# A change to a kernel

A Trainium2 kernel in raw Bass. Each change is traced through the code before it is run; then its result is given, and at the end why.

## The inputs

From the reference program:

~~~python
D_MODEL = 1024
BATCH = 1
SEQ = 1024
DEPTH = 1
DEC_BATCH = 1
DEC_SEQ = 32
PAST_LEN = 256
CHUNK = 64
A_HEADS = 8
A_DK = 128
A_DV = 128
A_WIDTH = A_HEADS * A_DK
POOL_WINDOWS = (2, 4, 8, 16)
POOL_GROUPS = 4
POOL_GDIM = 128
B_WIDTH = POOL_GROUPS * POOL_GDIM
POOL_BUF = max(POOL_WINDOWS) - 1
D_FF = 2816
PLE_DIM = 256
IN_WIDTH = 4 * A_WIDTH + B_WIDTH + 2 * D_MODEL
IN_SPLITS = (A_WIDTH, 2 * A_WIDTH, 3 * A_WIDTH, 4 * A_WIDTH,
             4 * A_WIDTH + B_WIDTH, 4 * A_WIDTH + B_WIDTH + D_MODEL)
N_NORMS = 8
EPS = 1e-6
kernel_name = 'hgrn2_pool_macaron_streaming_step'
_drawn_inputs = setup_inputs
def setup_inputs(seed: int = 0) -> dict:
    key = jax.random.key(seed)
    ks = jax.random.split(key, 24)
    def nrm(k, shape, scale):
        return jax.random.normal(k, shape, jnp.float32) * scale
    return {
        'x_prompt': nrm(ks[0], (BATCH, SEQ, D_MODEL), 1.0),
        'x_sample': nrm(ks[1], (DEC_BATCH, DEC_SEQ, D_MODEL), 1.0),
        'p_prompt': nrm(ks[2], (DEPTH, BATCH, SEQ, PLE_DIM), 1.0),
        'p_sample': nrm(ks[3], (DEPTH, DEC_BATCH, DEC_SEQ, PLE_DIM), 1.0),
        'state_hgrn': nrm(ks[4], (DEPTH, DEC_BATCH, A_HEADS, A_DK, A_DV), 0.5),
        'state_pool': nrm(ks[5], (DEPTH, DEC_BATCH, POOL_BUF, B_WIDTH), 1.0),
        'norm_gains': 1.0 + nrm(ks[6], (DEPTH, N_NORMS, D_MODEL), 0.02),
        'lb_logits': nrm(ks[7], (DEPTH + 1, A_WIDTH), 0.1),
        'w_ffn1_gu': nrm(ks[8], (DEPTH, D_MODEL, 2 * D_FF), D_MODEL ** -0.5),
        'w_ffn1_down': nrm(ks[9], (DEPTH, D_FF, D_MODEL), D_FF ** -0.5),
        'w_in': nrm(ks[10], (DEPTH, D_MODEL, IN_WIDTH), D_MODEL ** -0.5),
        'a_gnorm': 1.0 + nrm(ks[11], (DEPTH, A_DV), 0.02),
        'w_a_up': nrm(ks[12], (DEPTH, A_WIDTH, D_MODEL), A_WIDTH ** -0.5),
        'w_pool': nrm(ks[13], (DEPTH, POOL_GROUPS, POOL_GDIM, POOL_GDIM), POOL_GDIM ** -0.5),
        'pool_scale': 1.0 + nrm(ks[14], (DEPTH, B_WIDTH), 0.1),
        'w_b_up': nrm(ks[15], (DEPTH, B_WIDTH, D_MODEL), B_WIDTH ** -0.5),
        'w_out': nrm(ks[16], (DEPTH, D_MODEL, D_MODEL), D_MODEL ** -0.5),
        'w_ffn2_gu': nrm(ks[17], (DEPTH, D_MODEL, 2 * D_FF), D_MODEL ** -0.5),
        'w_ffn2_down': nrm(ks[18], (DEPTH, D_FF, D_MODEL), D_FF ** -0.5),
        'w_ple_proj': nrm(ks[19], (DEPTH, PLE_DIM, D_MODEL), PLE_DIM ** -0.5),
        'w_ple_gate': nrm(ks[20], (DEPTH, D_MODEL, D_MODEL), D_MODEL ** -0.5),
    }
def setup_inputs(seed=0):
    import zlib
    import numpy as np
    out = dict(_drawn_inputs(seed))
    spreads = {}
    factors = {}
    for name, (base, spread) in spreads.items():
        noise = np.random.default_rng([zlib.crc32(name.encode()), seed]).standard_normal(out[name].shape)
        drawn = base * np.exp(spread * noise) if base else spread * noise
        out[name] = __import__('jax').numpy.asarray(drawn.astype(out[name].dtype))
    for name, factor in factors.items():
        out[name] = (out[name] * factor).astype(out[name].dtype)
    return out
~~~

## The kernel

This version passes the check below. Parts that the changes do not touch are left out, as marked.

~~~python
from contextlib import ExitStack
import concourse.bass as bass
from concourse import mybir
ALU = mybir.AluOpType
ACT = mybir.ActivationFunctionType
F32 = mybir.dt.float32
F16 = mybir.dt.float16
BF16 = mybir.dt.bfloat16
U8 = mybir.dt.uint8
AX_X = mybir.AxisListType.X
P = 128
D_MODEL, SEQ, DEC_SEQ, D_FF = 1024, 1024, 32, 2816
# ... lines 13 to 17 left out
KF = D_FF // P
# ... lines 19 to 23 left out
C = 64
NC = (T + C - 1) // C
TP = NC * C
PT = SEQ // C
# ... lines 28 to 65 left out
HG_PIECES = (["vT"] * 3 + ["kT"] * 3 + ["L32"] * 2 + ["L16"] * 2 + ["D16"] * 2
             + ["P"] * 5 + ["OT"] * 3 + ["O"] * 4)
HG_LAST = (["vT"] * 3 + ["OT"] * 3 + ["kT"] * 3 + ["L32"] * 2 + ["L16"] * 2 + ["D16"] * 2
           + ["P"] * 5 + ["O"] * 4)
POOL_ORDER = (3, 2, 0, 1)
HEAD_UNITS = ((4, 5, 2, 3), (2, 3, -4, -3), (6, 7, 4, 5), (-4, -3, -2, -1))
TOK_TILES = [(0, 4), (4, 7), (7, 9)]
# ... lines 73 to 95 left out
def y_tiles(q):
    tiles, m0 = [], 0
    for name in Y_STAGES[q]:
# ... lines 99 to 104 left out
        for i, kind in enumerate(s["kinds"]):
            tiles += [(name, i, pos, m0 + t // step, g)
                      for pos, (t, g) in enumerate(jobs_of(name, kind)) if t % step == step - 1]
# ... lines 108 to 126 left out
GATE_BUFS = 4
# ... lines 128 to 130 left out
def y_adds(q, m, g):
    tiles = [(m2, g2) for _, _, _, m2, g2 in y_tiles(q)]
    before = tiles[:tiles.index((m, g)) + 1]
    return q * (KD - 1) * G + sum(m2 > 0 for m2, _ in before)
# ... lines 135 to 139 left out
class Plan:
    def __init__(self):
        uses = [0] * 8
# ... lines 143 to 190 left out
    def unit(self, name, i, u, kind=None):
# ... lines 192 to 223 left out
    def piece(self, head, kind, r):
        if isinstance(head, int) and head == HEADS:
            return 5 + r, HEADS * (len(HG_PIECES) // 4) + (self.hg_base[5 + r] - 1)
        order = HG_LAST if isinstance(head, int) and head == HEADS - 1 else HG_PIECES
        n = order.index(kind) + r
        b = 4 + n % 4
        left_out = b > 4 and not (isinstance(head, int) and head == 0 and kind != "O")
        return b, head * (len(HG_PIECES) // 4) + (self.hg_base[b] + n // 4 - left_out)
# ... lines 232 to 236 left out
        kind = s["kinds"][i] if isinstance(i, int) else "M"
# ... lines 238 to 241 left out
        b, uses = self.job(name, i, jobs_of(name, kind).index((t, G - 1)))
# ... lines 243 to 273 left out
    def inc(self, ins, k=1):
# ... lines 275 to 288 left out
def build(nc, xT, pT, weights, cols, lbT, consts, masks, inv_count, state_in, pool_in,
          out_x, out_states, out_pools):
    plan = Plan()
    with ExitStack() as ctx:
        def sb(name, shape, dt):
            return ctx.enter_context(nc.sbuf_tensor(name, shape, dt))
        def sem(name):
            return ctx.enter_context(nc.semaphore(name))
        ops = sb("ops", [P, 2, PRODUCTS, KH, 2 * N], F16)
        hid = sb("hid", [P, KF, G, 2 * N], F16)
# ... lines 299 to 311 left out
        bank = [ctx.enter_context(nc.psum_tensor(f"bank{b}", [P, 512], F32)) for b in range(8)]
# ... lines 313 to 317 left out
        spill = nc.dram_tensor("spill", (4, P, 2, FOLDS, 2 * N), F16, kind="Internal").ap()
# ... lines 319 to 359 left out
        def square_buf(q, n):
            return bank[LAST_BANKS + n % 2][:, 0:N] if q in (0, 2) else pair_buf[:, n % 2, :]
# ... lines 362 to 364 left out
        def rinv(c):
            return bank[norm_bank(c)][:, 0:N]
# ... lines 367 to 425 left out
        vtok = area[:, 10 * TP:10 * TP + 9 * P]
        ktok = area[:, 10 * TP + 9 * P:10 * TP + 18 * P]
# ... lines 428 to 433 left out
        osq = ktok
        R0 = area[:, 10 * TP + 18 * P + TP:10 * TP + 18 * P + TP + 512]
        def orow(head, j):
            if j == 8:
                return work[0:C, 18 * P + 4 * N:19 * P + 4 * N]
# ... lines 439 to 447 left out
        mask_raw = u1[:, 0:3 * C]
# ... lines 449 to 468 left out
        bank_full = [sem(f"bank_full{b}") for b in range(8)]
        bank_read = [sem(f"bank_read{b}") for b in range(8)]
# ... lines 471 to 474 left out
        x_loaded = [[sem(f"x_loaded{g}_{n}") for n in range(SQUARE_PARTS)] for g in range(G)]
# ... lines 476 to 539 left out
        def load_x(eng, g):
            for n, (ks, x) in enumerate(xhalves(0, g)):
# ... lines 542 to 552 left out
        def freed_sem(b):
            return {None: unit_used, "sums": wsum_ready, "ready": unit_ready, "scaled": scaled}[b] if b not in range(8) else bank_full[b]
        @block.sync
        def _(sp):
# ... lines 557 to 593 left out
            def load_folds(name, f, j, k):
                b, uses = plan.product(name, DOWN_PAIRS * j - 1, k, 1) if j else plan.product(
                    UPS[f][1], STAGES[UPS[f][1]]["pairs"] - 1, k, 1)
                sp.wait_ge(bank_full[b], uses + 1)
# ... lines 598 to 601 left out
            for name in ORDER:
# ... lines 603 to 669 left out
                for q in (0, 2):
                    if name == Y_STAGES[q][1]:
                        pairs = Y_STAGES[q][0]
                        for k in (2, 3, 4):
                            b, uses = plan.product(pairs, STAGES[pairs]["pairs"] - 1, k, 1)
                            sp.wait_ge(bank_full[b], uses + 1)
# ... lines 676 to 680 left out
            for g in range(G):
                for n, ks in enumerate(parts_of(UPDATE_PARTS[3])):
# ... lines 683 to 686 left out
        def _(pool):
# ... lines 688 to 732 left out
            def pads():
                last = "ffn1_last"
                b, uses = plan.job(last, 0, G * len(STAGES[last]["ks"]) - 1)
                pool.wait_ge(bank_full[b], uses + 1)
# ... lines 737 to 741 left out
                nc.gpsimd.memset(smask.rearrange("p (c t) -> p c t", t=C)[:, :, 0], 0.0).then_inc(pads_set, 1)
# ... lines 743 to 773 left out
        def _(pe):
# ... lines 775 to 777 left out
            def turn(name, i, kind, rhs, ready=None, hooks=None, order=None, ts=None):
# ... lines 779 to 781 left out
                for pos, (t, g) in enumerate(jobs_of(name, kind)):
# ... lines 783 to 786 left out
                    for k in range(s["ks"][t]):
# ... lines 788 to 796 left out
                        out = bank[b][:, 0:N]
# ... lines 798 to 801 left out
                        if end:
                            mm.then_inc(bank_full[b], 1)
# ... lines 804 to 811 left out
            def pair(name, p, ready=None, hooks=None, rhs=None):
                kh = kh_of(name, p) if isinstance(p, int) else KH
                rhs = rhs or (lambda k, e, kk, w: ops[:, e, k, kk, w * N:(w + 1) * N])
                for k in range(PRODUCTS):
                    slot = plan.slot(name, OP_SLOT + k)
                    for e in range(2):
# ... lines 818 to 823 left out
                        out = bank[b][:, 0:N]
# ... lines 825 to 833 left out
                        mm.then_inc(bank_full[b], 1)
# ... lines 835 to 893 left out
            def piece(head, kind, r, fill):
                b, uses = plan.piece(head, kind, r)
                take(b, uses)
                fill(b).then_inc(bank_full[b], 1)
            def head_transposes(head, kind, src):
                for r, (j0, j1) in enumerate(TOK_TILES):
                    def fill(b, j0=j0, j1=j1):
                        for j in range(j0, j1):
                            w = min(P, TP - j * P)
                            last = nc.tensor.transpose(bank[b][0:w, (j - j0) * P:(j - j0 + 1) * P],
                                                       src[:, j * P:j * P + w], ident)
                        return last
                    piece(head, kind, r, fill)
            def score_part(kind, kk, qq, c):
                keys, queries = kk[:, c * C:(c + 1) * C], qq[:, c * C:(c + 1) * C]
                if kind == "L32":
                    return keys[:, 0:32], queries[:, 32:C]
# ... lines 911 to 913 left out
            def head_scores(head, kind, kk, qq):
                wide = C if kind == "D16" else 32
                for r, (c0, c1) in enumerate([(0, PT), (PT, NC)]):
                    def fill(b, c0=c0, c1=c1):
                        for c in range(c0, c1):
                            h0, at = C * (c % 2), (c - c0) // 2 * wide
                            keys, queries = score_part(kind, kk, qq, c)
                            out = bank[b][h0:h0 + keys.shape[1], at:at + wide]
# ... lines 922 to 925 left out
                    piece(head, kind, r, fill)
            def head_updates(head, rs):
                banks = [plan.piece(head, "P", r) for r in rs]
                for b, uses in banks:
                    take(b, uses)
                for n in range(len(P_CHUNKS[rs[0]])):
                    for r, (b, _) in zip(rs, banks):
                        c = P_CHUNKS[r][n]
                        h0, j = C * (c % 2), c // 2
                        mm = nc.tensor.matmul(bank[b][:, n * P:(n + 1) * P],
                                              ktok[h0:h0 + C, j * P:(j + 1) * P],
                                              vtok[h0:h0 + C, j * P:(j + 1) * P], start=True, stop=True)
                        if n == len(P_CHUNKS[r]) - 1:
                            mm.then_inc(bank_full[b], 1)
            def head_outputs(head):
                pe.wait_ge(chain_ready, head + 1)
                for r, (j0, j1) in enumerate(O_PAIRS):
                    def fill(b, j0=j0, j1=j1):
                        for j in range(j0, j1):
                            w = min(P, TP - j * P)
                            nc.tensor.matmul(bank[b][0:w, (j - j0) * P:(j - j0 + 1) * P], att[0:w, j * P:j * P + w],
                                             vtok[0:w, j * P:(j + 1) * P],
                                             start=(j == j0), stop=True, skip_group_check=True)
                        for c in range(max(2 * j0, 1), min(2 * j1, NC)):
                            h0, n = C * (c % 2), c // 2 - j0
                            last = nc.tensor.matmul(bank[b][h0:h0 + C, n * P:(n + 1) * P],
                                                    W[5][:, c * C:(c + 1) * C], Sn(c - 1 if c < PT else S_IN),
                                                    start=False, stop=True, skip_group_check=True)
                        return last
                    piece(head, "O", r, fill)
            def output_transposes(turn_head, head):
                for r in range(len(O_PAIRS)):
                    b, uses = plan.piece(head, "O", r)
                    pe.wait_ge(bank_read[b], uses + 1)
                for r, (j0, j1) in enumerate(TOK_TILES):
                    def fill(b, j0=j0, j1=j1):
                        for j in range(j0, j1):
                            w = min(P, TP - j * P)
                            last = nc.tensor.transpose(bank[b][:, (j - j0) * P:(j - j0) * P + w],
                                                       orow(head, j)[0:w, :], ident[0:w, 0:w])
                        return last
                    piece(turn_head, "OT", r, fill)
# ... lines 968 to 978 left out
            def head_hooks(h):
# ... lines 980 to 982 left out
                return [{
                    (1, 1): [lambda: values(h), lambda: head_transposes(hh, "vT", V)] + (norms if last else []),
                    (2, 1): [lambda: operands(hh, 1), lambda: head_transposes(hh, "kT", W[3])],
# ... lines 986 to 1046 left out
        def _(act):
# ... lines 1048 to 1063 left out
            def prep(name, i, *us):
                s = STAGES[name]
                for u in us:
# ... lines 1067 to 1073 left out
                    nc.scalar.activation(tmp, raw(slot), ACT.Copy, scale=WS).then_inc(unit_scaled, 1)
                    act.wait_ge(unit_scaled, n)
                    nc.scalar.activation(high(slot), tmp, ACT.Copy).then_inc(unit_high, 1)
            def squares(p, g):
                for part, ks in enumerate(parts_of(SQUARE_PARTS)):
# ... lines 1079 to 1087 left out
            def h_high(p, g, parts=range(PARTS)):
                n = G * p + g
                for part in parts:
                    k0, k1 = part * PART, (part + 1) * PART
                    act.wait_ge(hfull_ready, PARTS * n + part + 1)
                    nc.scalar.activation(h_part(p, g, k0, k1, 0), hq(p, g)[:, k0:k1, :], ACT.Copy)\
                        .then_inc(hhi_ready, 1)
            def silus(f, ns):
                pairs = [pos for pos, (t, _) in enumerate(jobs_of(UPS[f][0], "G")) if t % 2 == 0]
                for n in ns:
# ... lines 1098 to 1102 left out
                    act.wait_ge(bank_full[b], uses + 1)
                    nc.scalar.activation(pair_buf[:, n % 2, :], bank[b][:, 0:N], ACT.Silu, scale=1.0 / WS)\
                        .then_inc(bank_read[b], 1)
            def scale(name, p):
                per = 2 if "passes" in STAGES[name] else 1
                kh = kh_of(name, p) if isinstance(p, int) else KH
                for n, u in enumerate((0, 2, 1, 3)):
# ... lines 1110 to 1114 left out
                    nc.scalar.activation(raw(slot, kh), raw(src, kh), ACT.Copy, scale=WS).then_inc(scaled, 1)
            SOURCE = {0: (scaled, 1), 1: (scaled, 3), 2: (wsum_ready, 2), 3: (wsum_ready, 3),
                      4: (wsum_ready, 1), 5: (wsum_ready, 4), 6: (scaled, 4)}
            def to_high(name, p, ks, freed):
                for k in ks:
# ... lines 1120 to 1126 left out
                    nc.scalar.activation(high(slot, kh), weight_source(name, k, kh), ACT.Copy).then_inc(whi_ready, 1)
# ... lines 1128 to 1143 left out
            def t_high(p, n, at, es=range(2)):
                for g in {2: (0, 1), 3: (0, 1), 1: (2,)}.get(n, ()) if p == 1 else ():
                    act.wait_ge(x_saved[g], saves(1, g))
                for e in es:
                    act.wait_ge(t_summed, 8 * p + at[e])
                    nc.scalar.activation(t_op(n, e, 0), t_sum_of(p, n, e), ACT.Copy).then_inc(t_hi, 1)
# ... lines 1150 to 1215 left out
            def hidden_highs(f, i, odd):
# ... lines 1217 to 1221 left out
                for e in range(2):
                    act.wait_ge(full_ready, full_count(f, i, e))
                    nc.scalar.activation(hidden(i + 2, e)[:, :, 0:N], full_tile(odd, e).rearrange("p (g n) -> p g n", g=2),
                                         ACT.Copy).then_inc(full_high, 1)
            def even_high_half(f, kk, tiles):
# ... lines 1227 to 1230 left out
                nc.scalar.activation(fold_buf(0, kk)[:, :, 0:N], tiles[0][:, :, 0, :], ACT.Copy).then_inc(even_high, 1)
            def odd_high_half(f, kk, m, tiles):
# ... lines 1233 to 1236 left out
                if isinstance(kk, int) and kk == FOLDS - 1:
                    b, uses = plan.product(UPS[f][1], KF - 3, 1, 1)
                    act.wait_ge(bank_full[b], uses + 1)
                buf = fold_buf(m, kk)
                if m == 1:
                    nc.scalar.activation(buf[:, :, 0:N], tiles[0][:, :, 1, :], ACT.Copy).then_inc(odd_high, 1)
                else:
                    nc.scalar.activation(buf[:, :, :, 0:N], tiles[2], ACT.Copy).then_inc(odd_high, 1)
# ... lines 1245 to 1254 left out
            def odd_store(f, kk, m):
# ... lines 1256 to 1260 left out
                dst = spill[2:4, :, :, kk, :] if isinstance(kk, int) else spill[2:4, :, :, bass.ds(kk, 1), :].rearrange(
                    "j p e a c -> j p e (a c)")
                act.dma_start(dst.rearrange("j p e c -> p e j c"), fold_buf(2, kk)).then_inc(spilled[2], 16)
# ... lines 1264 to 1270 left out
            def evac_y(q, name, i, pos, m, g):
# ... lines 1272 to 1275 left out
                act.wait_ge(bank_full[b], uses + 1)
                ins = square_y(q, m, g, bank[b][:, 0:N], 1.0 / WS)
                if m:
                    ins.then_inc(ysq_ready, 1)
                nc.scalar.activation(y_tile(q, g, m), bank[b][:, 0:N], ACT.Copy, scale=gain(2 * q + 1, m))\
                    .then_inc(bank_read[b], 1)
            def summed_y(q, m, g):
# ... lines 1283 to 1287 left out
                nc.scalar.activation(y, y, ACT.Copy, scale=gain(2 * q + 1, m)).then_inc(y_gained, 1)
# ... lines 1289 to 1323 left out
            def down(q):
# ... lines 1325 to 1343 left out
                def evac(tiles):
                    for tile in tiles:
                        evac_y(q, *tile)
                        for name, i, us in after.get(tile[:3], []):
                            prep(name, i, *us)
                if q == 1:
                    evac(before[:1])
                    for g in range(G):
                        load_back(act, q, g)
                    evac(before[1:])
# ... lines 1354 to 1356 left out
                evac(last[0])
# ... lines 1358 to 1360 left out
                evac(last[1][:AHEAD[q]])
                squares(q + 1, 0)
                evac(last[1][AHEAD[q]:])
                for g in range(1, G):
# ... lines 1365 to 1388 left out
                    evac(after_g[:AHEAD_FULL])
                    squares(q + 1, g)
                    h_high(q + 1, g - 1)
                    evac(after_g[AHEAD_FULL:])
# ... lines 1393 to 1403 left out
            def head0_tile(t, g):
                b, uses = plan.head0_job(t, g)
                act.wait_ge(bank_full[b], uses + 1)
# ... lines 1407 to 1409 left out
            def wait_piece(head, kind, r):
                b, uses = plan.piece(head, kind, r)
                act.wait_ge(bank_full[b], uses + 1)
            def v_copy(g):
                b = head0_tile(0, g)
                nc.scalar.activation(gcols(V, g), bank[b][:, 0:N], ACT.Copy, scale=1.0 / WS).then_inc(bank_read[b], 1)
            def og_sigmoid(g):
                b = head0_tile(1, g)
                nc.scalar.activation(hidv[:, 0, g, :], bank[b][:, 0:N], ACT.Sigmoid, scale=1.0 / WS)\
                    .then_inc(sigmoid_ready, 1)
            def q_sigmoid(g):
                b = head0_tile(2, g)
                nc.scalar.activation(gcols(Q, g), bank[b][:, 0:N], ACT.Sigmoid, scale=1.0 / WS).then_inc(sigmoid_ready, 1)
            def f_sigmoid(g):
                b = head0_tile(3, g)
                nc.scalar.activation(gcols(K_, g), bank[b][:, 0:N], ACT.Sigmoid, scale=-1.0 / WS)\
                    .then_inc(bank_read[b], 1)
            def chained(name, p, k, e):
                b, uses = plan.product(name, p, k, e)
                act.wait_ge(bank_full[b], uses + 1)
                return b
            def chain_copies(name, p, k):
                for e in range(2):
                    b = chained(name, p, k, e)
                    nc.scalar.activation(chain_copy(k, e), bank[b][:, 0:N], ACT.Copy, scale=1.0 / WS)\
# ... lines 1435 to 1447 left out
            def orows(head):
                for r, (j0, j1) in enumerate(O_PAIRS):
                    b, _ = plan.piece(head, "O", r)
                    for j in range(j0, j1):
                        w = min(P, TP - j * P)
                        ins = nc.scalar.activation(orow(head, j)[0:w, :], bank[b][0:w, (j - j0) * P:(j - j0 + 1) * P],
                                                   ACT.Copy, scale=osum[0:w, j:j + 1])
                    ins.then_inc(bank_read[b], 1)
            def split_of(h):
                return hid[:, h, :, :] if isinstance(h, int) else hid[:, bass.ds(h, 1), :, :].rearrange(
                    "p a g n -> p (a g) n")
            def onorm_high(head, o):
                for r in range(len(TOK_TILES)):
                    b, uses = plan.piece(head + 1, "OT", r)
                    act.wait_ge(bank_read[b], uses + 1)
                nc.scalar.activation(split_of(head)[:, :, 0:N], o[:, 0:T].rearrange("p (g n) -> p g n", g=G), ACT.Copy)\
                    .then_inc(o_high, 1)
            def logf(head):
                act.wait_ge(k_ready, head + 1)
                if not (isinstance(head, int) and head == 0):
                    for r in range(2):
                        wait_piece(head - 1, "D16", r)
                nc.scalar.activation(W[2], K_, ACT.Ln, scale=-1.0, bias=one).then_inc(logf_ready, 1)
            def exp(out, in_, scale):
                nc.scalar.activation(out, in_, ACT.Exp, scale=scale).then_inc(exp_ready, 1)
            def exps_32(head):
                act.wait_ge(diff_ready, head * 4 + 1)
                exp(W[3], W[3], 1.0)
                act.wait_ge(diff_ready, head * 4 + 2)
                exp(halves(W[0], 64, False), halves(W[0], 64, False), -1.0)
                exp(halves(W[0], 64, True), halves(W[0], 64, True), 1.0)
            def exps_16(head):
                act.wait_ge(diff_ready, head * 4 + 3)
                exp(halves(W[1], 32, False), halves(W[1], 32, False), -1.0)
                exp(halves(W[1], 32, True), halves(W[1], 32, True), 1.0)
                act.wait_ge(diff_ready, head * 4 + 4)
                exp(W[4], W[2], -1.0)
                act.wait_ge(exp_ready, head * 9 + 6)
                exp(W[2], W[2], 1.0)
            def exps_decay(head):
                act.wait_ge(cum_ready, head + 1)
                exp(eg[:], GG.rearrange("p (c t) -> p c t", t=C)[:, :, C - 1], 1.0)
# ... lines 1490 to 1495 stand in the diff
                    b, _ = plan.piece(head, "O", r)
                    full = min(j1, PT // 2)
                    ins = nc.scalar.activation(osq[:, j0 * P:full * P], bank[b][:, 0:(full - j0) * P], ACT.Square)
                    if j1 > full:
                        ins = nc.scalar.activation(osq[0:C, full * P:j1 * P],
                                                   bank[b][0:C, (full - j0) * P:(j1 - j0) * P], ACT.Square)
                    ins.then_inc(osq_ready, 1)
            def state_load(head):
                if not (isinstance(head, int) and head == 0):
                    wait_piece(head - 1, "O", 3)
                else:
                    act.wait_ge(h_ready, PARTS * 2 * G)
                    act.wait_ge(pads_set, 4)
                    act.wait_ge(x_saved[G - 1], saves(1, G - 1))
                src = state_in[head] if isinstance(head, int) else state_in[
                    bass.ds(head, 1), :, :].rearrange("a k v -> k (a v)")
                act.dma_start(Sn(S_IN), src).then_inc(state_loaded, 16)
            def state_store(head):
                act.wait_ge(chain_ready, head + 1)
                for w, n in ((0, PT - 1), (1, S_OUT)):
                    dst = out_states[w, head] if isinstance(head, int) else out_states[
                        w, bass.ds(head, 1), :, :].rearrange("a k v -> k (a v)")
                    act.dma_start(dst, Sn(n)).then_inc(state_stored, 16)
            def head_turn(h, with_norm, u_turn=False):
                hh = h - 1
                p0, p1 = h * 2 - 2, h * 2 - 1
                freed0, freed1 = product_before("heads", p0), product_before("heads", p1)
                logf(hh)
                if with_norm:
                    orstd(h - 2)
                state_load(hh)
                if isinstance(h, int) and h == 1:
                    t_high(1, 4, (7, 8))
                if with_norm:
                    orows(h - 2)
                chain_copies("heads", p0, 0)
                if isinstance(h, int) and h == 1:
# ... lines 1533 to 1543 stand in the diff
                if u_turn:
                    onorm_high(h - 2, W[5])
                to_high("heads", p1, (0, 1), freed0)
                if u_turn:
                    for e in range(2):
                        u_copy(POOL_ORDER[0], p0, e)
                    u_stores(POOL_ORDER[0])
                else:
                    for e in range(2):
                        b = chained("heads", p0, 5, e)
                        nc.scalar.activation(gcols(V, 2 * e + 1), bank[b][:, 0:N], ACT.Copy, scale=1.0 / WS)\
                            .then_inc(bank_read[b], 1)
                to_high("heads", p1, (2,), freed0)
                exps_decay(hh)
                to_high("heads", p1, (3, 4), freed0)
                if not u_turn:
                    nc.scalar.preload_act_table_set("silu_and_others")
                chain_copies("heads", p1, 0)
                if u_turn:
                    sums_read("heads", p0, 3)
                    u_stores(POOL_ORDER[1])
                else:
                    sums_read("heads", p0, 3, 6)
                    og = og_slot(h)
                    nc.scalar.activation(og, og, ACT.Silu).then_inc(og_ready, 1)
                    act.wait_ge(operand_ready, hh * 8 + 8)
                    sums_read("heads", p0, 1, 5)
                    nc.scalar.activation(Q[:, 0:T], V[:, 0:T], ACT.Silu).then_inc(q_ready, 1)
                to_high("heads", p1, (5, 6), freed0)
                if u_turn:
                    prep("pools", 0, 0)
                    scale("gates", 0)
                    high0 = first_highs("gates")
                    def ahead(*ks):
                        high0(*ks)
                else:
# ... lines 1580 to 1605 left out
                else:
# ... lines 1607 to 1609 left out
                    for e in range(2):
                        b = chained("heads", p1, 5, e)
                        nc.scalar.activation(gcols(K_, 2 * e + 1), bank[b][:, 0:N], ACT.Sigmoid, scale=-1.0 / WS)\
# ... lines 1613 to 1617 left out
            def u_copy(j, p, e):
# ... lines 1619 to 1621 left out
                ins = nc.scalar.activation(U[j][:, UP + g * N:UP + g * N + end], bank[b][:, 0:end],
                                           ACT.Copy, scale=1.0 / WS)
                if end < N:
                    ins = nc.scalar.activation(U[j][:, US:US + DEC_SEQ], bank[b][:, end:N], ACT.Copy, scale=1.0 / WS)
                ins.then_inc(bank_read[b], 1)
                act.wait_ge(bank_read[b], plan.product("heads", p, 5, e)[1] + 1)
            def pooled_high(n):
# ... lines 1629 to 1631 left out
                nc.scalar.activation(pooled[j][:, :, 0:N], POOL_BUFS[n % 2][:, 0:T].rearrange("p (g n) -> p g n", g=G),
                                     ACT.Copy).then_inc(pooled_hi_ready, 1)
# ... lines 1634 to 1638 left out
            def mixed_high(t):
                for g in range(G):
                    b, uses = plan.job("pools", 0, t * G + g)
                    act.wait_ge(bank_full[b], uses + 1)
                    nc.scalar.activation(hid[:, MIX0 + POOL_ORDER[t], g, 0:N], bank[b][:, 0:N], ACT.Copy,
                                         scale=pscale(POOL_ORDER[t])).then_inc(mixed_hi_ready, 1)
            def gates():
                def gate_turn(m, dst_a, dst_b, last=False):
# ... lines 1647 to 1671 left out
                    for e in range(2):
                        b = chained("gates", m, 5, e)
                        nc.scalar.activation(dst_a[:, (2 * e + 1) * N:(2 * e + 2) * N], bank[b][:, 0:N],
# ... lines 1675 to 1695 left out
            def y_gain(n):
                _, _, _, m, g = y_tiles(3)[n]
                y = hidv[:, Y0 + m, g, :]
                nc.scalar.activation(y, y, ACT.Copy, scale=gain(7, m))
            def gate_sigmoids(ns):
                for n in ns:
                    name, i, pos, m, g = y_tiles(3)[n]
                    ba, uses_a = plan.job(name, i, pos - 1)
                    if n >= GATE_BUFS:
                        _, _, _, m2, g2 = y_tiles(3)[n - GATE_BUFS]
                        act.wait_ge(ysq_added, y_adds(3, m2, g2))
                    act.wait_ge(bank_full[ba], uses_a + 1)
                    nc.scalar.activation(gate_buf(n), bank[ba][:, 0:N], ACT.Sigmoid, scale=1.0 / WS)\
# ... lines 1709 to 1798 left out
        def _(dve):
# ... lines 1800 to 1833 left out
            def h_split(p, g):
                c = CALLS.index(("pre", p, g))
                def full(part):
# ... lines 1837 to 1840 left out
                for part in range(PARTS):
                    full(part)
# ... lines 1843 to 1853 left out
            def post(q, g, y=None, parts=None):
# ... lines 1855 to 1860 left out
                for n, ks in list(enumerate(parts_of(UPDATE_PARTS[q])))[parts or slice(None)]:
# ... lines 1862 to 1871 left out
            def down(q):
                before, last = seam_tiles(q)
                def add(ts):
                    for *_, m, g in ts:
# ... lines 1876 to 1933 left out
            def products(f, ns):
                name = UPS[f][0]
                pairs = [(pos, t, g) for pos, (t, g) in enumerate(jobs_of(name, "G")) if t % 2]
                for n in ns:
# ... lines 1938 to 1941 left out
                    dst, full = hid[:, t // 2, g, :], hidv[:, KF - 2 + t // 2, g, :]
                    dve.wait_ge(bank_read[ba], uses_a + 1)
                    dve.wait_ge(bank_full[b], uses + 1)
                    V_.scalar_tensor_tensor(out=full, in0=bank[b][:, 0:N], scalar=1.0 / WS, in1=s,
# ... lines 1946 to 1949 left out
                    step(V_.tensor_scalar(dst[:, 0:N], full, 1.0, None, ALU.mult))
                    V_.tensor_tensor(dst[:, N:2 * N], full, dst[:, 0:N], ALU.subtract).then_inc(hidden_ready, 1)
# ... lines 1952 to 1966 left out
            def pair(f, p, odd, between={}):
                name = UPS[f][1]
                def tile(k, e, partial=None):
# ... lines 1970 to 1973 left out
                    dve.wait_ge(bank_full[b], uses + 1)
                    return bank[b][:, 0:N], bank_read[b]
# ... lines 1976 to 2101 left out
            def down_pairs(q):
# ... lines 2103 to 2105 left out
                for p in range(pairs):
                    j, mp = divmod(p, DOWN_PAIRS)
                    def tile(k, e, partial=None):
# ... lines 2109 to 2112 left out
                        dve.wait_ge(bank_full[b], uses + 1)
                        return bank[b][:, 0:N], bank_read[b]
                    def dst(n, odd, e):
# ... lines 2116 to 2131 left out
                    for e in range(2):
                        src, read = tile(1, e, 0)
                        V_.tensor_tensor(dst(0, 0, e), src, s1(e), ALU.add).then_inc(read, 1)
# ... lines 2135 to 2148 left out
                    if p == DOWN_PAIRS + 1 and q == 0:
                        dve.wait_ge(masks_loaded, 16)
                        step(V_.tensor_copy(msk[:].rearrange("p m (r c) -> p m r c", c=C), mask_raw.rearrange(
                            "p (m c) -> p m c", m=3).unsqueeze(2).to_broadcast([P, 3, 512 // C, C])))
                    for e in range(2):
                        src, read = tile(4, e, 3)
                        V_.tensor_tensor(dst(1, 1, e), src, u3(e), ALU.add).then_inc(read, 1)
                    for e in range(2):
                        src, read = tile(5, e)
                        V_.tensor_tensor(dst(0, 1, e), src, u2(e), ALU.add).then_inc(read, 1)
                    for e in range(2):
                        src, read = tile(6, e)
                        V_.tensor_tensor(dst(1, 0, e), src, u3(e), ALU.add).then_inc(read, 1)
                    if j:
                        for n, ks in enumerate(((1, 5), (4, 6))):
# ... lines 2164 to 2175 left out
            def silu(t, dst, g, n):
                b, _ = plan.head0_job(t, g)
                dve.wait_ge(sigmoid_ready, n)
                V_.scalar_tensor_tensor(out=dst, in0=bank[b][:, 0:N], scalar=1.0 / WS, in1=dst,
                                        op0=ALU.mult, op1=ALU.mult).then_inc(bank_read[b], 1)
            def chain_sum(name, p, k, e, before, dst):
                b, uses = plan.product(name, p, before, e)
                dve.wait_ge(bank_read[b], uses + 1)
                b, uses = plan.product(name, p, k, e)
                dve.wait_ge(bank_full[b], uses + 1)
                parts = dst if isinstance(dst, list) else [(dst, 0, N)]
                for out, n0, n1 in parts:
                    ins = V_.scalar_tensor_tensor(out=out, in0=bank[b][:, n0:n1], scalar=1.0 / WS,
                                                  in1=chain_copy(before, e)[:, n0:n1], op0=ALU.mult, op1=ALU.add)
                ins.then_inc(bank_read[b], 1)
            def sums_a(name, p, dst):
                for e in range(2):
                    chain_sum(name, p, 1, e, 0, dst(2 * e))
            def sums_b_odd(name, p, dst):
                for e in range(2):
                    chain_sum(name, p, 3, e, 4, dst(2 * e + 1))
            def sums_b_even(name, p, dst):
                for e in range(2):
                    chain_sum(name, p, 6, e, 2, dst(2 * e))
            def own_sums(name, p, *ks):
                for k in ks:
                    for e in range(2):
                        b, uses = plan.product(name, p, k, e)
                        dve.wait_ge(bank_read[b], uses + 1)
            def evac(head, kind, r, f):
                b, uses = plan.piece(head, kind, r)
                dve.wait_ge(bank_full[b], uses + 1)
                if kind in ("L32", "L16", "D16"):
                    if kind != "L32":
                        b1, uses1 = plan.piece(head, "L32" if kind == "L16" else "L16", r)
                        dve.wait_ge(bank_read[b1], uses1 + 1)
                    n = 2 + 2 * ("L32", "L16", "D16").index(kind) + r
# ... lines 2213 to 2226 stand in the diff
                tail = PT // 2 * P
                def pairs(b):
                    for h0 in (0, C):
                        if kind == "L32":
                            ins = V_.tensor_copy(att_pairs(h0, h0 + 32)[:, :, h0 + 32:h0 + C],
                                                 b[h0:h0 + 32, 0:256].rearrange("p (j t) -> p j t", t=32))
                        elif kind == "L16":
                            for n in range(2):
                                t0 = 32 * n + 16
                                ins = V_.copy_predicated(
                                    att_pairs(h0, h0 + C)[:, :, h0 + t0:h0 + t0 + 16],
                                    msk[h0:h0 + C, 1, :].rearrange("p (j t) -> p j t", t=C)[:, :, t0:t0 + 16],
                                    b[h0:h0 + C, 0:256].rearrange("p (j n t) -> p j n t", n=2, t=16)[:, :, n, :])
                        else:
                            ins = V_.copy_predicated(att_pairs(h0, h0 + C)[:, :, h0:h0 + C],
                                                     msk[h0:h0 + C, 2, :].rearrange("p (j t) -> p j t", t=C),
                                                     b[h0:h0 + C, 0:512].rearrange("p (j t) -> p j t", t=C))
                    return ins
                def own(b):
                    if kind == "L32":
                        return V_.tensor_copy(att[0:32, tail + 32:tail + C], b[0:32, 0:32])
                    if kind == "D16":
                        return V_.copy_predicated(att[0:C, tail:TP], msk[0:C, 2, 0:C], b[0:C, 0:C])
                    for n in range(2):
                        t0 = 32 * n + 16
                        ins = V_.copy_predicated(att[0:C, tail + t0:tail + t0 + 16], msk[0:C, 1, t0:t0 + 16],
                                                 b[0:C, 16 * n:16 * n + 16])
                    return ins
                evac(head, kind, 0, pairs)
                evac(head, kind, 1, own)
            def chunks(a, w):
                return a.rearrange("p (b w) -> p b w", w=w)
            def halves(a, w, right):
                v = a.rearrange("p (b s w) -> p b s w", s=2, w=w // 2)
                return v[:, :, 1 if right else 0, :]
            def minus_ref(out, w, at):
# ... lines 2263 to 2276 left out
            def onorm(head, o):
                if not (isinstance(head, int) and head == 0):
                    dve.wait_ge(og_ready, head)
                for r, (j0, j1) in enumerate(TOK_TILES):
                    t0, t1 = j0 * P, min(j1 * P, T)
                    b, uses = plan.piece(head + 1, "OT", r)
                    dve.wait_ge(bank_full[b], uses + 1)
                    V_.scalar_tensor_tensor(out=o[:, t0:t1], in0=bank[b][:, 0:t1 - t0], scalar=anorm,
                                            in1=og_of(head)[:, t0:t1], op0=ALU.mult, op1=ALU.mult)\
                        .then_inc(bank_read[b], 1)
            def output_sums(head):
                for r, (j0, j1) in enumerate(O_PAIRS):
                    dve.wait_ge(osq_ready, head * len(O_PAIRS) + (r + 1))
                    full = min(j1, PT // 2)
                    ins = V_.tensor_reduce(osum[:, j0:full], osq[:, j0 * P:full * P].rearrange("p (j d) -> p j d", d=P),
                                           AX_X, ALU.add)
                    if j1 > full:
                        ins = V_.tensor_reduce(osum[0:C, full:j1], osq[0:C, full * P:j1 * P], AX_X, ALU.add)
                    ins.then_inc(osum_ready, 1)
            def onorm_low(head, o):
                s16 = hid[:, head, :, :] if isinstance(head, int) else hid[:, bass.ds(head, 1), :, :].rearrange(
                    "p a g n -> p (a g) n")
                dve.wait_ge(o_high, head + 1)
                V_.tensor_tensor(s16[:, :, N:2 * N], o[:, 0:T].rearrange("p (g n) -> p g n", g=G), s16[:, :, 0:N],
                                 ALU.subtract).then_inc(head_ready, 1)
            def operand(out, in0, head, n):
                dve.wait_ge(exp_ready, head * 9 + n)
                V_.tensor_tensor(out, out, in0, ALU.mult).then_inc(operand_ready, 1)
            def og_of(h):
                return hidv[:, h, :, :].rearrange("p g n -> p (g n)") if isinstance(h, int) else \
                    hidv[:, bass.ds(h, 1), :, :].rearrange("p a g n -> p (a g n)")
            def u_part(j):
                def dst(g):
                    end = min((g + 1) * N, SEQ) - g * N
                    parts = [(U[j][:, UP + g * N:UP + g * N + end], 0, end)]
                    return parts + ([(U[j][:, US:US + DEC_SEQ], end, N)] if end < N else [])
                return dst
            def in_tokens(a):
                return lambda g: gcols(a, g)
            def head_turn(h, with_norm, u_turn=False):
                hh = h - 1
                p0, p1 = h * 2 - 2, h * 2 - 1
                if u_turn:
                    a0, b0, a1, b1 = (u_part(j) for j in POOL_ORDER)
                else:
                    a0, b0, a1, b1 = in_tokens(V), in_tokens(og_of(h)), in_tokens(K_), in_tokens(V)
                dve.wait_ge(logf_ready, hh + 1)
                V_.tensor_tensor_scan(GG, smask, W[2], 0.0, ALU.mult, ALU.add).then_inc(cum_ready, 1)
                if isinstance(h, int) and h == 1:
                    t_lows(1, 4)
                    dve.wait_ge(t_ready, 14)
                if not (isinstance(h, int) and h == 1):
                    sums_b_even("heads", h * 2 - 3, in_tokens(V))
                dve.wait_ge(cum_ready, hh + 1)
                v = chunks(GG, C)
# ... lines 2332 to 2338 stand in the diff
                    t_lows(1, 1)
                minus_ref(W[1], 32, 15)
                minus_ref(W[2], 16, 7)
                operand(halves(W[0], 64, False), halves(K_, 64, False), hh, 2)
                if not (isinstance(hh, int) and hh == 0):
                    dve.wait_ge(q_ready, hh)
# ... lines 2345 to 2351 stand in the diff
                    for r in range(len(TOK_TILES)):
                        b, uses = plan.piece(hh, "OT", r)
                        dve.wait_ge(bank_read[b], uses + 1)
                sums_b_odd("heads", p0, b0)
                evac_scores(hh, "L32")
                operand(W[4], K_, hh, 6)
                operand(W[2], Q, hh, 7)
                if u_turn:
                    onorm_low(h - 2, W[5])
                evac_scores(hh, "L16")
                sums_b_even("heads", p0, b0)
                evac_scores(hh, "D16")
                operand(W[5], Q, hh, 9)
                dve.wait_ge(exp_ready, hh * 9 + 8)
                dve.wait_ge(state_loaded, hh * 16 + 16)
                if not (isinstance(hh, int) and hh == 0):
                    dve.wait_ge(state_stored, hh * 32)
                for rs in ((0, 1), (2, 3), (4,)):
                    if rs[0] == 2:
                        sums_a("heads", p1, a1)
                    for r in rs:
                        b, uses = plan.piece(hh, "P", r)
                        dve.wait_ge(bank_full[b], uses + 1)
                    for c in sorted(c for r in rs for c in P_CHUNKS[r]):
                        r = next(r for r in rs if c in P_CHUNKS[r])
                        b, uses = plan.piece(hh, "P", r)
                        n = P_CHUNKS[r].index(c)
                        src = bank[b][:, n * P:(n + 1) * P]
                        if c == 0:
                            ins = V_.tensor_copy(Sn(0), src)
                        elif c < PT:
                            ins = V_.scalar_tensor_tensor(out=Sn(c), in0=Sn(c - 1), scalar=eg[:, c:c + 1], in1=src,
                                                          op0=ALU.mult, op1=ALU.add)
                        else:
                            ins = V_.scalar_tensor_tensor(out=Sn(S_OUT), in0=Sn(S_IN), scalar=eg[:, c:c + 1],
                                                          in1=src, op0=ALU.mult, op1=ALU.add)
# ... lines 2388 to 2414 left out
            def pooling(n, p, *ks, between=None):
# ... lines 2416 to 2424 left out
                else:
# ... lines 2426 to 2429 left out
                    for k in range(steps):
                        dst = bufs[k % 2]
                        step(V_.tensor_tensor(dst[:, 2 * m - 1:end], src[:, 2 * m - 1:end], src[:, m - 1:end - m], ALU.add))
                        src, m = dst, 2 * m
# ... lines 2434 to 2448 left out
            def mixed_low(t):
                for g in range(G):
                    n = t * G + g
                    b, uses = plan.job("pools", 0, n)
                    dst = hid[:, MIX0 + POOL_ORDER[t], g, :]
                    dve.wait_ge(mixed_hi_ready, n + 1)
                    V_.scalar_tensor_tensor(out=dst[:, N:2 * N], in0=bank[b][:, 0:N], scalar=pscale(POOL_ORDER[t]),
                                            in1=dst[:, 0:N], op0=ALU.mult, op1=ALU.subtract).then_inc(bank_read[b], 1)
# ... lines 2457 to 2461 left out
            def gated(m, t, g, s):
# ... lines 2463 to 2468 left out
                dve.wait_ge(bank_full[b], uses + 1)
                V_.scalar_tensor_tensor(out=s, in0=bank[b][:, 0:N], scalar=1.0 / WS, in1=s,
                                        op0=ALU.mult, op1=ALU.mult).then_inc(bank_read[b], 1)
                return lambda: dve.wait_ge(bank_read[b], uses + 1)
            def join(a, s, dst):
                step(V_.tensor_tensor(a, a, s, ALU.add))
                step(V_.tensor_scalar(dst[:, 0:N], a, 1.0, None, ALU.mult))
                V_.tensor_tensor(dst[:, N:2 * N], a, dst[:, 0:N], ALU.subtract).then_inc(mixed_ready, 1)
# ... lines 2477 to 2507 left out
            def joins(m, a, s, dst):
                there = []
                for g in range(G):
                    there.append(gated(m, 1, g, s(g)))
                    if g == 1:
                        there[0]()
                        join(a(0), s(0), dst(0))
                for g in range(1, G):
                    there[g]()
                    join(a(g), s(g), dst(g))
# ... lines 2518 to 2522 left out
            for g in range(2):
                for n, ks in enumerate(parts_of(SQUARE_PARTS)):
# ... lines 2525 to 2562 left out
            def gated_product(n):
# ... lines 2564 to 2567 left out
                dve.wait_ge(bank_full[b], uses + 1)
                V_.scalar_tensor_tensor(out=hidv[:, Y0 + m, g, :], in0=bank[b][:, 0:N],
                                        scalar=1.0 / WS, in1=gate_buf(n),
                                        op0=ALU.mult, op1=ALU.mult).then_inc(bank_read[b], 1)
            def gated_add(n):
                *_, m, g = y_tiles(3)[n]
                add_square(3, m, g)
            def gated_products(ns):
                for n in ns:
                    gated_product(n)
                    *_, m, g = y_tiles(3)[n]
# ... lines 2579 to 2589 left out
def kernel(x_prompt, x_sample, p_prompt, p_sample, state_hgrn, state_pool, norm_gains, lb_logits,
# ... lines 2591 to 2644 left out
    cols = np.concatenate([by_partition(norm_gains[0]), by_partition(a_gnorm[0]), by_partition(pool_scale[0]),
                           np.full((P, 1), EPS, f32), np.ones((P, 1), f32)], axis=1)
    s, t = np.arange(P)[:, None] % C, np.arange(C)[None, :]
    masks = np.stack([(s < 32) & (t >= 32),
                      (s // 32 == t // 32) & (s % 32 < 16) & (t % 32 >= 16),
                      (s // 16 == t // 16) & (s <= t)], axis=1).astype(f32).reshape(P, 3 * C)
# ... lines 2651 to 2676 left out
~~~

## The check

Each version is built for the chip and then run in the instruction-level simulator with its race detector on. The run must end, and the outputs must be finite and agree with the reference within bounds. A version can fail by a data race, a semaphore race, a deadlock, NaN or inf, wrong values, a read of memory that it has not written, or a refusal by the build. The simulator fills memory that was never written with NaN and refuses most reads of bytes that still belong to an earlier tile. The race detector takes semaphore waits and drains, with what follows from them, as order. Queue order serves between TensorE's matmuls and transposes, except in the row-tile case below; on another engine it does not order a compute instruction's write after an earlier compute instruction's read, whatever the distance. It also counts as data races, when nothing orders them, two engines on one PSUM bank and 32-partition quadrant, reads included; two matmuls from different row tiles of one tiling mode into one bank and quadrant; and two Pool instructions in which different Q7 cores both read or both write the same 16 partitions, the cores being counted from each operand's start partition. A wait on an engine's compute instruction covers its earlier compute instructions. Most reads of SBUF or PSUM bytes last written under another tensor's name are refused, padding included.

## Change 1, to the kernel above

~~~diff
--- before.py
+++ after.py
@@ -1490,6 +1490,16 @@
                 if isinstance(head, int) and head == HEADS - 1:
                     act.wait_ge(head_ready, head)
                 exp(W[5], GG, 1.0)
+            def by_tokens(head, kind, dst):
+                for r, (j0, j1) in enumerate(TOK_TILES):
+                    wait_piece(head, kind, r)
+                    b, _ = plan.piece(head, kind, r)
+                    full = min(j1, PT // 2)
+                    ins = nc.scalar.activation(dst[:, j0 * P:full * P], bank[b][:, 0:(full - j0) * P], ACT.Copy)
+                    if j1 > full:
+                        ins = nc.scalar.activation(dst[0:C, full * P:j1 * P],
+                                                   bank[b][0:C, (full - j0) * P:(j1 - j0) * P], ACT.Copy)
+                    ins.then_inc(bank_read[b], 1)
             def osquares(head):
                 for r, (j0, j1) in enumerate(O_PAIRS):
                     wait_piece(head, "O", r)
@@ -1533,11 +1543,13 @@
                     first_highs("heads")(4)
                     t_high(1, 1, (1, 3))
                 exps_32(hh)
+                by_tokens(hh, "vT", vtok)
                 if isinstance(h, int) and h == 1:
                     first_highs("heads")(5, 6)
                 else:
                     to_high("heads", p0, (5, 6), product_before("heads", h * 2 - 3))
                 chain_copies("heads", p0, 2)
+                by_tokens(hh, "kT", ktok)
                 exps_16(hh)
                 chain_copies("heads", p0, 4)
                 scale("heads", p1)
@@ -2213,14 +2225,6 @@
                     V_.tensor_copy(mark[:, n:n + 1], mark[:, 0:1])
                 f(bank[b]).then_inc(bank_read[b], 1)
                 return b, uses
-            def evac_tok(head, kind, dst):
-                def copy(b, j0, j1):
-                    if j1 == 9:
-                        V_.tensor_copy(dst[:, j0 * P:8 * P], b[:, 0:(8 - j0) * P])
-                        return V_.tensor_copy(dst[0:C, 8 * P:9 * P], b[0:C, (8 - j0) * P:(9 - j0) * P])
-                    return V_.tensor_copy(dst[:, j0 * P:j1 * P], b[:, 0:(j1 - j0) * P])
-                for r, (j0, j1) in enumerate(TOK_TILES):
-                    evac(head, kind, r, lambda b: copy(b, j0, j1))
             def att_pairs(p0, p1):
                 return att[p0:p1, 0:PT // 2 * P].rearrange("p (j t) -> p j t", t=P)
             def evac_scores(head, kind):
@@ -2332,7 +2336,6 @@
                 V_.tensor_tensor(chunks(W[3], C), v[:, :, C - 1:C].to_broadcast([P, NC, C]), v, ALU.subtract)\
                     .then_inc(diff_ready, 1)
                 minus_ref(W[0], 64, 31)
-                evac_tok(hh, "vT", vtok)
                 sums_a("heads", p0, a0)
                 operand(W[3], K_, hh, 1)
                 if isinstance(h, int) and h == 1:
@@ -2345,7 +2348,6 @@
                 operand(halves(W[0], 64, True), halves(Q, 64, True), hh, 3)
                 if u_turn:
                     onorm(h - 2, W[5])
-                evac_tok(hh, "kT", ktok)
                 operand(halves(W[1], 32, False), halves(K_, 32, False), hh, 4)
                 operand(halves(W[1], 32, True), halves(Q, 32, True), hh, 5)
                 if u_turn:
~~~

### Trace

1. The diff, hunk by hunk.
 - Hunk 1 adds `by_tokens(head, kind, dst)` on the Scalar queue. For each of `TOK_TILES` it waits on the piece, copies the PSUM bank into `dst` and increments `bank_read[b]`.
 - Hunk 2 calls `by_tokens(hh, "vT", vtok)` after `exps_32(hh)`, and `by_tokens(hh, "kT", ktok)` after `chain_copies("heads", p0, 2)`.
 - Hunk 3 deletes `evac_tok` from the Vector queue; it waited on `bank_full`, copied and incremented `bank_read`.
 - Hunk 4 deletes `evac_tok(hh, "vT", vtok)`, which stood directly before `sums_a("heads", p0, a0)`.
 - Hunk 5 deletes `evac_tok(hh, "kT", ktok)`, which stood before `operand(halves(W[1], 32, False), ...)`.

2. Shapes in `by_tokens`. PT = 1024 // 64 = 16, so `PT // 2` = 8.
 - Trip (0, 4): full = 4, `dst[:, 0:512]` from `bank[:, 0:512]`.
 - Trip (4, 7): full = 7, `dst[:, 512:896]` from columns 0:384.
 - Trip (7, 9): full = 8, `dst[:, 896:1024]` from 0:128, then `dst[0:64, 1024:1152]` from `bank[0:64, 128:256]`.
 - The transposes for j = 8 write `w = min(128, 1088 - 1024)` = 64 rows, so the last copy reads only written bytes. The ranges equal those of the deleted `copy`. The Trainium skill's PSUM page lets ScalarE read PSUM, and the destination is SBUF, so the operands are legal.

3. Banks and counts. `HG_PIECES` puts vT at n = 0, 1, 2 (banks 4, 5, 6) and kT at n = 3, 4, 5 (banks 7, 4, 5). L32 follows on 6, 7, L16 on 4, 5, D16 on 6, 7, and P on 4, 5, 6, 7, 4. Each `by_tokens` trip makes one increment on its last instruction, as `evac` did. Could the Scalar increment for kT r=1 on bank 4 and the Vector increment for L16 r=0 on bank 4 meet one wait in either order? L16 is filled only after `take(b, uses)`, which belongs to the earlier use's read, and the Vector read follows `bank_full` of that fill. The two increments are chained, and the count is unchanged.

4. Does TensorE see `vtok` and `ktok` before `head_updates`? vT r=0 and kT r=1 are on bank 4, and vT r=1 and kT r=2 on bank 5; `take` of P r=0 and r=1 comes after them. vT r=2 (bank 6) and kT r=0 (bank 7) come before the L32 fills on those banks, which TensorE takes earlier. In `HG_LAST`, kT is at n = 6, 7, 8 (banks 6, 7, 4), followed by L32 r=1 on 6, L16 r=0 on 7 and L16 r=1 on 4. Every copy lies before a later take, so the consumer side is ordered.

5. `osq = ktok`: can the Scalar write of `ktok` overtake the Vector read of `osq` for the previous head in `output_sums`? With `with_norm`, `orstd(h - 2)` and `orows(h - 2)` come earlier in the Scalar turn, and `orows` uses `osum`. The wait inside `orstd` is left out; nothing printed shows a failure there. The later `osquares` write comes after the O pieces' `bank_full`, hence after TensorE's reads of `ktok`.

6. Deadlock. Scalar now blocks on vT after `exps_32`. The vT pieces take banks 4 to 6, after the first turn last read by O pieces through `orows`, earlier in the Scalar queue. kT sits in hook (2, 1) behind `operands(hh, 1)`, which the Vector `operand(W[3], K_, hh, 1)` satisfies from `exps_32`. In the last head, kT r=1 on bank 7 needs OT r=0 read by `onorm`. Vector reaches that with `exp_ready` up to hh * 9 + 3, given before the Scalar kT wait. No cycle appears in the printed lines.

7. Now the waits removed with hunk 4. `evac` held `dve.wait_ge(bank_full[b], uses + 1)` for each of the three vT pieces. That put Vector behind the TensorE transposes, and therefore behind TensorE's reads of their source, which is V: `head_transposes(hh, "vT", V)` reads `src[:, j * P:j * P + w]` for j = 0..8, all of V. Which Vector instruction follows? `sums_a("heads", p0, a0)`, and in an ordinary turn `a0 = in_tokens(V)`. So the next Vector instruction writes V, the very source.

8. Does anything left order that write after the transposes? Take h = 1: hh = 0, p0 = 0. `sums_a` calls `chain_sum(name, p, 1, e, 0, dst(2 * e))`.
 - For e = 0 it waits on `bank_read` of product (k=0, e=0), incremented by the Scalar `chain_copies("heads", p0, 0)`. That stands before `exps_32` and before the new `by_tokens`.
 - It then waits on `bank_full` of product (k=1, e=0).
 - It then writes `gcols(V, 0)`.
 
 The hook is `(1, 1): [lambda: values(h), lambda: head_transposes(hh, "vT", V)]`, keyed by k and e of `pair`'s loops. Its call line is left out. Placed after product (1, 1), neither wait reaches it. Placed before product (1, 1), it still comes after (1, 0), so the e = 0 wait does not cover it.

9. Could an earlier Vector wait cover it? Before `sums_a` come `logf_ready`, `cum_ready`, for h = 1 `t_lows(1, 4)` and the `t_ready` wait, and the subtractions with `minus_ref(W[0], 64, 31)`. Vector's own semaphores give no TensorE order, and `logf` precedes `by_tokens` on Scalar. The first Scalar count after vT that Vector meets is in `exps_16` (exp_ready hh * 9 + 4 and up), well after `sums_a`. `operand(W[3], K_, hh, 1)` comes after `sums_a` too, and needs only `exps_32`. The write of V group 0 is therefore unordered against the transposes' read of V.

10. Middle trip, say h = 4: `a0` is again `in_tokens(V)`, p0 = 6, same waits, same gap. The `u_turn` goes through `u_part`. For e = 1 the target is `gcols(V, 2)`, with the same question about (1, 1). Only g = 0 and 2 are written here; the Scalar writes of V at product 5 come after `by_tokens` and stay covered.

11. Hunk 5's removed wait covered TensorE's read of `W[3]`. The next writer of `W[3]` is the following turn, after Vector has waited on L32 and P pieces issued later on TensorE, so that one closes.

12. Weighing. Copies, counts, consumers and progress hold. The deleted vT wait was also what kept Vector's new V values behind TensorE's reads of the old ones, and the move to Scalar leaves that pair without order in each ordinary turn, beginning at h = 1. The forecast is a data race on V in SBUF between the vT transposes and the `sums_a` write; overwritten values would be the later consequence.

Verdict before the run: it fails with a data race (chance of passing: 6 in 100).

### Result

The version failed with a data race.

~~~text
RaceCondition: Single-core race (core 0)
WRITE(hid) without proper synchronization with prior op READ(hid) which is PE instruction #6117, but this WRITE is only synchronized with PE instructions through #6104.
Prior Instruction I-5463 :  PE Matmult wait:S[bank_read4]>=62 out=[dt.float32@bank4_set:[[512, 128], [1, 128]]] in=[dt.float32@cst_set:[[256, 128], [1, 128]], dt.float32@hid_set+8448:[[23232, 128], [1, 128]]] start_tensor_calc=True stop_tensor_calc=True is_transpose=True tile_size=(128, 128) tile_position=(0, 0) 
Current Instruction I-19023 : DVE TensorScalarPtr wait:S[bank_full2]>=67 out=[dt.float32@hid_set+8448:[[23232, 128], [1, 264]]] in=[dt.float32@bank2_set:[[512, 128], [1, 264]], 0.03125, dt.float32@work_set+2304:[[3696, 128], [1, 264]]] op0=AluOpType.mult reverse0=False op1=AluOpType.add reverse1=False apply_transpose=False is_tensor_scalar_addr=False is_scalar_tensor_tensor=True is_tensor_tensor_scan=False negate_second_output=False  update:S[bank_read2]++1
~~~

## Trying a fix

Steps 7 to 9 found it: PE #6117 is the bank4 vT transpose reading V at hid+8448; the DVE `chain_sum` write there waits only on bank_full2>=67, covering PE through #6104. A repair can return the vT `bank_full` waits to Vector before `sums_a`; copies stay on Scalar.

~~~diff
--- before.py
+++ after.py
@@ -2337,4 +2337,7 @@
                     .then_inc(diff_ready, 1)
                 minus_ref(W[0], 64, 31)
+                for r in range(len(TOK_TILES)):
+                    b, uses = plan.piece(hh, "vT", r)
+                    dve.wait_ge(bank_full[b], uses + 1)
                 sums_a("heads", p0, a0)
                 operand(W[3], K_, hh, 1)
~~~

The three waits put Vector behind all vT transposes before V is written. They stand where `evac_tok` waited, and add no increment. The vT fills need nothing that Vector does later, so no cycle shows. For kT, `exp_ready` 4 follows the Scalar copies. The remaining risk is a second fault behind the first: the Scalar writes of `vtok` or `ktok` against earlier users of that memory, or the left-out wait in `orstd`. A pass is likelier than not. Chance of passing: 80 in 100.

The patched version passed the check.

The pass confirms that the vT waits before `sums_a` close the race; no chip run was made. The patch cures the fault and keeps both moved copies. "waits only on bank_full2>=67" is false: `chain_sum` first does `dve.wait_ge(bank_read[b], uses + 1)`. The third wait is on the piece with columns from 896, which the V groups 0 and 2 do not reach. It holds `sums_a` behind that piece too, as the kernel before the change did; waits per group inside `sums_a` would be another place. That the vT fills need nothing that Vector does later rested in part on left-out lines, the bodies of `take` and `values` and the place of the hooks; the pass settles it for the simulator only.

## Why change 1 failed

The check does not let a write go unordered after another engine's earlier read. Before the change, the `bank_full` waits in `evac`, reached through `evac_tok(hh, "vT", vtok)`, supplied that order for V as a side effect of the copy. The Trainium skill's architecture page calls unsynced concurrent access to one memory a real hazard between engines. A chip could thus transpose numbers of the next head; this is not run.

The trace in hindsight. The forecast was right. Steps 7 to 9 decided it.

Step 10's "same waits" holds for `chain_sum`. Before it, at h = 4, the `t_ready` wait is absent and `sums_b_even("heads", h * 2 - 3, in_tokens(V))` runs first. Its products are those of p = 5, before the current pair p0 = 6, so the gap stands.

Step 8 left the call line of the hooks open but found the e = 0 write unordered in either place; the message bears that out. Step 5 rested on the left-out wait in `orstd`. The patched version keeps both `by_tokens` calls, so the doubts of steps 3 to 6 and 11 close for the simulator. The message names one pair of instructions, and its `bank_full2>=67` is the count of product (k=1, e=0) at p0 = 0, so "beginning at h = 1" is borne out.

To carry over. When a PSUM evacuation moves from one engine to another, check whether the old engine's wait also kept its later writes behind TensorE's reads of its operands, here the transpose source V, not only whether the copied data still reaches its consumers.
